# A change to a kernel

A Trainium2 kernel in Tile. Each change is traced through the code before it is run; then its result is given, and at the end why.

## The inputs

From the reference program:

~~~python
D_MODEL = 1024
BATCH = 1
SEQ = 256
DEPTH = 2
GRID_W = 64
CTX_LEN = 256
HEAD_DIM = 64
A_Q_HEADS = 8
A_KV_HEADS = 2
C_Q_HEADS = 8
C_KV_HEADS = 2
WINDOW = 128
BLOCK = 128
CONV_CH = D_MODEL // 2
CONV_K = 3
D_FF = 2816
N_BRANCH = 3
N_MOD = 9
ROPE_THETA = 10000.0
EPS = 1e-6
NEG_INF = -1e30
SCALE = HEAD_DIM ** -0.5
A_Q = A_Q_HEADS * HEAD_DIM
A_KV = A_KV_HEADS * HEAD_DIM
C_Q = C_Q_HEADS * HEAD_DIM
C_KV = C_KV_HEADS * HEAD_DIM
KV_SIZES = (A_KV, A_KV, C_KV, C_KV)
IN_SIZES = KV_SIZES + (A_Q, C_Q, CONV_CH, CONV_CH, CONV_CH)
KV_COLS = sum(KV_SIZES)
IN_COLS = sum(IN_SIZES)
kernel_name = 'hybrid_dit_parallel_mixers'
_drawn_inputs = setup_inputs
def setup_inputs(seed: int = 0) -> dict:
    key = jax.random.key(seed)
    ks = jax.random.split(key, 20)
    def nrm(k, shape, scale):
        return jax.random.normal(k, shape, jnp.float32) * scale
    return {
        'x': nrm(ks[0], (BATCH, SEQ, D_MODEL), 1.0),
        'c': nrm(ks[1], (BATCH, D_MODEL), 1.0),
        'ctx': nrm(ks[2], (BATCH, CTX_LEN, D_MODEL), 1.0),
        'c_ctx': nrm(ks[3], (D_MODEL,), 1.0),
        'w_ada': nrm(ks[4], (DEPTH, D_MODEL, N_MOD * D_MODEL), 0.5 * D_MODEL ** -0.5),
        'b_ada': nrm(ks[5], (DEPTH, N_MOD * D_MODEL), 0.02),
        'norm_g': 1.0 + nrm(ks[6], (DEPTH, 3, D_MODEL), 0.05),
        'ffn_w_gate': nrm(ks[7], (DEPTH, 2, D_MODEL, D_FF), D_MODEL ** -0.5),
        'ffn_w_up': nrm(ks[8], (DEPTH, 2, D_MODEL, D_FF), D_MODEL ** -0.5),
        'ffn_w_down': nrm(ks[9], (DEPTH, 2, D_FF, D_MODEL), D_FF ** -0.5),
        'w_in': nrm(ks[10], (DEPTH, D_MODEL, IN_COLS), D_MODEL ** -0.5),
        'qk_g': 1.0 + nrm(ks[11], (DEPTH, 4, HEAD_DIM), 0.05),
        'sink_a': nrm(ks[12], (DEPTH, A_Q_HEADS), 0.5),
        'conv_w': nrm(ks[13], (DEPTH, CONV_K, CONV_CH), CONV_K ** -0.5),
        'w_pa': nrm(ks[14], (DEPTH, A_Q, D_MODEL), A_Q ** -0.5),
        'w_pb': nrm(ks[15], (DEPTH, CONV_CH, D_MODEL), CONV_CH ** -0.5),
        'w_pc': nrm(ks[16], (DEPTH, C_Q, D_MODEL), C_Q ** -0.5),
        'w_gate': nrm(ks[17], (DEPTH, D_MODEL, N_BRANCH * D_MODEL), D_MODEL ** -0.5),
        'b_gate': nrm(ks[18], (DEPTH, N_BRANCH * D_MODEL), 0.02),
        'w_o': nrm(ks[19], (DEPTH, D_MODEL, D_MODEL), D_MODEL ** -0.5),
    }
def setup_inputs(seed=0):
    import zlib
    import numpy as np
    out = dict(_drawn_inputs(seed))
    spreads = {}
    factors = {'ctx': 2.978, 'qk_g': 8.0, 'sink_a': 8.0, 'b_gate': 8.0}
    for name, (base, spread) in spreads.items():
        noise = np.random.default_rng([zlib.crc32(name.encode()), seed]).standard_normal(out[name].shape)
        drawn = base * np.exp(spread * noise) if base else spread * noise
        out[name] = __import__('jax').numpy.asarray(drawn.astype(out[name].dtype))
    for name, factor in factors.items():
        out[name] = (out[name] * factor).astype(out[name].dtype)
    return out
~~~

## The kernel

This version passes the check below. Parts that the changes do not touch are left out, as marked.

~~~python
from contextlib import ExitStack
import concourse.bass as bass
from concourse import mybir
from concourse._compat import with_exitstack
F32 = mybir.dt.float32
F32R = mybir.dt.float32r
BF16 = mybir.dt.bfloat16
I32 = mybir.dt.int32
AF = mybir.ActivationFunctionType
ALU = mybir.AluOpType
AX = mybir.AxisListType
P = 128
D = 1024
KD = D // P
S = 256
T = 2 * S
DEPTH = 2
DFF = 2816
KF = DFF // P
NMOD = 9
NH = 8
HD = 64
CONV = 512
EPS = 1e-6
SCALE = HD ** -0.5
WB = 256
TAIL = 2
HEAD = 2
LAG_SQ, LAG_RSTD, LAG_MOD, LAG_QS, LAG_SM = 1.3, 2.0, 1.3, 6.5, 6.0
IDN, COS, SIN, MSK, BLK, CONST_COLS = 0, 128, 384, 640, 896, 898
class Queue:
    def __init__(self):
        self.now, self.count, self.steps = 0.0, 0, []
    def put(self, lag, tag, step):
        self.count += 1
        self.steps.append((self.now + lag, self.count, tag, step))
    def passed(self, span):
        self.now += span
        while self.steps and min(self.steps)[0] <= self.now:
            self.take(min(self.steps))
    def finish(self, *tags):
        while any(s[2] in tags for s in self.steps):
            self.take(min(s for s in self.steps if s[2] in tags))
    def take(self, step):
        self.steps.remove(step)
        step[3]()
@with_exitstack
def trunk(ctx, tc, x, c, ctxt, c_ctx, w_ada, b_ada, norm_g, ffn_w_gate, ffn_w_up, ffn_w_down,
          w_in, qk_g, sink_a, conv_w, w_pa, w_pb, w_pc, w_gate, b_gate, w_o, consts, out):
    nc = tc.nc
    const = ctx.enter_context(tc.tile_pool(name="const", bufs=1))
    act = ctx.enter_context(tc.tile_pool(name="act", bufs=1))
    rawp = ctx.enter_context(tc.tile_pool(name="rawp", bufs=3))
    wsp = ctx.enter_context(tc.tile_pool(name="wsp", bufs=3))
    small = ctx.enter_context(tc.tile_pool(name="small", bufs=2))
    acc_p = ctx.enter_context(tc.tile_pool(name="acc", bufs=4, space=bass.MemoryType.PSUM))
    aux_p = ctx.enter_context(tc.tile_pool(name="aux", bufs=4, space=bass.MemoryType.PSUM))
    def acc():
        return acc_p.tile([P, T], F32, tag="acc", name="acc")
    def aux():
        return aux_p.tile([P, T], F32, tag="aux", name="aux")
    def rows(ap):
        return ap.rearrange("(k p) -> k p", p=P)
    def load_rows(t, r0, ap, engine):
        k = ap.shape[0]
        engine.dma_start(out=t[r0:r0 + k, :], in_=ap)
        return r0 + k
    cst = const.tile([P, CONST_COLS], F32, name="cst")
    nc.sync.dma_start(out=cst[:, IDN:IDN + P], in_=consts[:, IDN:IDN + P])
    xp = ctx.enter_context(ExitStack())
    xin_p = xp.enter_context(tc.tile_pool(name="xin", bufs=2))
    xin = []
    for src in (x[0], ctxt[0]):
        t = xin_p.tile([P, 2, D], F32, tag="xin", name="xin")
# ... lines 75 to 77 left out
    ident = cst[:, IDN:IDN + P]
# ... lines 79 to 81 left out
    rb = xin_p.tile([P, P], F32, name="rb", bufs=1)
# ... lines 83 to 88 left out
    def vector_rows(i, engine):
        ri = xin_p.tile([P, P], F32, tag="rows", name="ri", bufs=2)
        r = load_rows(ri, 0, rows(b_ada[i]), engine)
        r = load_rows(ri, r, norm_g[i].rearrange("a (k p) -> (a k) p", p=P), engine)
        return ri, load_rows(ri, r, rows(b_gate[i]), engine)
    vl_rows = [vector_rows(0, nc.scalar)]
    ones = const.tile([P, P], F32, name="ones")
    nc.vector.memset(ones, 1.0)
    expo = const.tile([P, 4], F32, name="expo")
    nc.vector.memset(expo, -0.5)
    def transposed_rows(t, n, name):
        ps = aux()
        nc.tensor.transpose(ps[:, :n], t[:n, :], ident[:n, :n])
        v = const.tile([P, n], F32, name=name)
        nc.vector.tensor_copy(v, ps[:, :n])
        return v
    c32 = const.tile([P, KD, 32], F32, name="c32")
# ... lines 106 to 113 left out
    ident_b = const.tile([P, P], BF16, name="ident_b")
    mask_b = const.tile([P, 2, P], BF16, name="mask_b")
    sel = const.tile([P, 32], F32, name="sel")
    pick = const.tile([P, 2, 32], F32, name="pick")
    sink_t = const.tile([P, DEPTH, NH], F32, name="sink_t")
    nsink_t = const.tile([P, DEPTH, NH], F32, name="nsink_t")
    def load_rest():
        nc.sync.dma_start(out=cst[:, P:], in_=consts[:, P:])
        nc.sync.dma_start(
            out=sink_t.rearrange("p l h -> p (l h)"),
            in_=sink_a.rearrange("l h -> (l h)").unsqueeze(0).to_broadcast([P, DEPTH * NH]),
        )
        vl_rows.append(vector_rows(1, nc.sync))
    def make_rest():
        vl.append(transposed_rows(*vl_rows[1], "vl1"))
        nc.vector.tensor_copy(ident_b, ident)
        nc.vector.tensor_copy(mask_b, cst[:, MSK:MSK + 2 * P].rearrange("p (a b) -> p a b", a=2))
        nc.vector.memset(sel, 0.0)
        nc.vector.tensor_copy(sel[:, 0:2], blk2)
        nc.vector.memset(pick, 0.0)
        for v in range(2):
            nc.vector.memset(pick[:, v, v:v + 1], 1.0)
        nc.vector.tensor_scalar(out=nsink_t, in0=sink_t, scalar1=-1.0, scalar2=None, op0=ALU.mult)
    def b_ada_v(i, k0, n):
        return vl[i][:, k0:k0 + n]
    def norm_v(i, a):
        return vl[i][:, 72 + KD * a:72 + KD * (a + 1)]
    def b_gate_v(i, k):
        return vl[i][:, 96 + k:97 + k]
    def load(src, k0, kc, c0, ncols=WB):
        raw = rawp.tile([P, KD, WB], F32, tag="raw", name="raw")
        nc.sync.dma_start(
            out=raw[:, :kc, :ncols],
            in_=src[k0 * P:(k0 + kc) * P, c0:c0 + ncols].rearrange("(k p) f -> p k f", p=P),
        )
        return raw
    def split_w(raw, kc, cols):
        wh = wsp.tile([P, KD, P], F32R, tag="wh", name="wh")
        wl = wsp.tile([P, KD, P], F32R, tag="wl", name="wl")
        nc.scalar.activation(out=wh[:, :kc], in_=raw[:, :kc, cols], func=AF.Copy)
        nc.vector.tensor_tensor(
            out=wl[:, :kc], in0=raw[:, :kc, cols], in1=wh[:, :kc].bitcast(F32), op=ALU.subtract
        )
        return wh, wl
    def split_x(xh, xl, src):
        nc.scalar.activation(out=xh, in_=src, func=AF.Copy)
        nc.vector.tensor_tensor(out=xl, in0=src, in1=xh.bitcast(F32), op=ALU.subtract)
    queue = Queue()
    def mm_chunk(ps, w, x, k0, kc, kt, ts):
        wh, wl = w
        for k in range(kc):
            xh, xl = (t[:, ts] for t in x(k0 + k))
            first, last = k0 + k == 0, k0 + k == kt - 1
            nc.tensor.matmul(ps, wh[:, k, :], xh, start=first, stop=False)
            nc.tensor.matmul(ps, wh[:, k, :], xl, start=False, stop=False)
            nc.tensor.matmul(ps, wl[:, k, :], xh, start=False, stop=last)
            queue.passed(3 * (ts.stop - ts.start) / 2400)
    mods = {}
    ada_ps = {}
    def ada_start(i):
        mods[i] = const.tile([P, NMOD * KD, 2], F32, name=f"mods{i}")
    def ada_load(pool, i, a, kp):
        raw = pool.tile([P, KD, WB], F32, tag="adar", name="adar", bufs=6)
        c0 = a * D + kp * WB
        nc.sync.dma_start(out=raw, in_=w_ada[i][:, c0:c0 + WB].rearrange("(k p) f -> p k f", p=P))
        return raw
    def ada_part(raw, i, a, kp):
        ps = aux()
        for k in range(KD):
            r4 = raw[:, k].rearrange("p (m j r) -> p j m r", j=4, r=32)
            for j in range(4):
                nc.tensor.matmul(
                    ps[32 * j:32 * j + 32, :WB // 4], c32[:, k, :], r4[:, j], start=(k == 0), stop=(k == KD - 1)
                )
        ada_done(i, a, ps, 2 * kp, 2)
    def ada_done(i, a, ps, k0=0, n=KD):
        tt = small.tile([P, S], F32, tag="t1k", name="ada_t", bufs=2)
        nc.vector.transpose(out=tt[:, :32 * n], in_=ps[:, :32 * n])
        m = mods[i][:, KD * a + k0:KD * a + k0 + n, :]
        nc.vector.tensor_tensor(
            out=m, in0=tt[:, :32 * n].rearrange("p (m r) -> p m r", r=32)[:, :, 0:2],
            in1=b_ada_v(i, KD * a + k0, n).unsqueeze(2).to_broadcast([P, n, 2]), op=ALU.add,
        )
        if a % 3 == 1:
            nc.vector.scalar_tensor_tensor(
                out=m, in0=m, scalar=1.0,
                in1=norm_v(i, a // 3)[:, k0:k0 + n].unsqueeze(2).to_broadcast([P, n, 2]),
                op0=ALU.add, op1=ALU.mult,
            )
        elif a in (2, 8):
            nc.vector.tensor_scalar(out=m, in0=m, scalar1=0.5, scalar2=None, op0=ALU.mult)
    class Side:
        def __init__(self):
            self.todo, self.loaded, self.acc, self.full = [], [], None, None
        def load(self, pool):
            if self.todo:
                i, a, k = self.todo.pop(0)
                raw = pool.tile([P, D], F32, tag="adar", name="adar", bufs=2)
                nc.sync.dma_start(out=raw, in_=w_ada[i][k * P:(k + 1) * P, a * D:(a + 1) * D])
                self.loaded.append((i, a, k, raw))
        def add(self, pool):
            if not self.loaded:
                return
            i, a, k, raw = self.loaded.pop(0)
            if k == 0:
                self.acc = pool.tile([P, 2, D], F32, tag="adac", name="adac", bufs=1)
            for v in range(2):
                if k == 0:
                    nc.vector.tensor_scalar(
                        out=self.acc[:, v], in0=raw, scalar1=c32[:, k, v:v + 1], scalar2=None, op0=ALU.mult
                    )
                else:
                    nc.vector.scalar_tensor_tensor(
                        out=self.acc[:, v], in0=raw, scalar=c32[:, k, v:v + 1], in1=self.acc[:, v],
                        op0=ALU.mult, op1=ALU.add,
                    )
            if k == KD - 1:
                self.full = (i, a, self.acc)
        def rows(self):
            if self.full is None:
                return
            i, a, acc_t = self.full
            self.full = None
            ps = aux()
            for v in range(2):
                r4 = acc_t[:, v].rearrange("p (m j r) -> p j m r", j=4, r=32)
                for j in range(4):
                    nc.tensor.matmul(
                        ps[32 * j:32 * j + 32, :S], pick[:, v], r4[:, j], start=(v == 0), stop=(v == 1)
                    )
            ada_done(i, a, ps)
        def step(self, pool, n):
            for _ in range(n):
                self.rows()
                self.add(pool)
                self.load(pool)
        def flush(self, pool):
            while self.loaded or self.full:
                self.rows()
                self.add(pool)
    ada_side = Side()
    def mod_v(i, a, k, v):
        return mods[i][:, KD * a + k, v:v + 1]
    xT = act.tile([P, KD, T], F32, name="xT")
    ssq = act.tile([P, T], F32, name="ssq")
    def square(k, ts, fold):
        if k == 0:
            nc.scalar.activation(out=ssq[:, ts], in_=xT[:, k, ts], func=AF.Square)
            return None
        sq = small.tile([P, T], F32, tag="t2k", name="sq", bufs=4)[:, :ts.stop - ts.start]
        nc.scalar.activation(out=sq, in_=xT[:, k, ts], func=AF.Square)
        if fold is None:
            return sq
        fold.tensor_tensor(out=ssq[:, ts], in0=ssq[:, ts], in1=sq, op=ALU.add)
    def rsqrt(v, n):
        y = small.tile([P, 32], F32, tag="rs_y", name="rs_y")[:, :n]
        t = small.tile([P, 32], F32, tag="rs_t", name="rs_t")[:, :n]
        nc.vector.tensor_scalar(
            out=y.bitcast(I32), in0=v.bitcast(I32), scalar1=1, scalar2=None, op0=ALU.logical_shift_right
        )
        nc.vector.tensor_scalar(
            out=y.bitcast(I32), in0=y.bitcast(I32), scalar1=-1.0, scalar2=float(0x5F3759DF),
            op0=ALU.mult, op1=ALU.add,
        )
        for _ in range(3):
            nc.vector.scalar_tensor_tensor(out=t, in0=y, scalar=-0.5, in1=y, op0=ALU.mult, op1=ALU.mult)
            nc.vector.tensor_tensor(out=t, in0=t, in1=v, op=ALU.mult)
            nc.vector.scalar_tensor_tensor(out=y, in0=t, scalar=1.5, in1=y, op0=ALU.add, op1=ALU.mult)
        return y
    def new_h():
        return [act.tile([P, KD, T], F32R, tag=t, name=t) for t in ("hh", "hl")]
    def parts_of(h):
        return lambda k: (h[0][:, k], h[1][:, k])
    def rstd(sums):
        var = small.tile([P, 2], F32, tag="var", name="var")
        nc.vector.tensor_scalar(
            out=var, in0=sums, scalar1=1.0 / D, scalar2=EPS, op0=ALU.mult, op1=ALU.add
        )
        nc.gpsimd.tensor_tensor(out=var, in0=var, in1=expo[:, 0:2], op=ALU.pow)
        rr = small.tile([P, 2, P], F32, tag="t1k", name="rr", bufs=2)
        for t in range(2):
            nc.scalar.activation(out=rr[:, t, :], in_=ident, func=AF.Copy, scale=var[:, t:t + 1])
        return rr
    def spread_rows(rr):
        bc = aux()
        for t in range(2):
            nc.tensor.matmul(bc[:, t * P:(t + 1) * P], ones, rr[:, t, :], start=True, stop=True)
        return bc
    def norm(v, loose, i, a, h):
        st = aux()
        parts = [ssq[:, v * S:(v + 1) * S]] + loose
        for t in range(2):
            for e, sq in enumerate(parts):
                nc.tensor.matmul(
                    st[:, t:t + 1], sq[:, t * P:(t + 1) * P], ones[:, 0:1], start=(e == 0), stop=(e == len(parts) - 1)
                )
        rr = rstd(st[:, 0:2])
        ts = slice(v * S, (v + 1) * S)
        def spread():
            bc = spread_rows(rr)
            for e in range(KD // 2):
                queue.put(e * LAG_MOD, v, lambda k=2 * e: modulate(k, bc))
        def modulate(k, bc):
            u = small.tile([P, 2, S], F32, tag="t2k", name="u", bufs=4)
            nc.vector.tensor_tensor(
                out=u, in0=xT[:, k:k + 2, ts], in1=bc[:, :S].unsqueeze(1).to_broadcast([P, 2, S]), op=ALU.mult
            )
            scale, shift = ([mod_v(i, 3 * a + r, k + e, v) for e in range(2)] for r in (1, 0))
            nc.scalar.activation(out=u[:, 0], in_=u[:, 0], func=AF.Identity, scale=scale[0], bias=shift[0])
            nc.gpsimd.tensor_scalar(
                out=u[:, 1], in0=u[:, 1], scalar1=scale[1], scalar2=shift[1], op0=ALU.mult, op1=ALU.add
            )
            split_x(h[0][:, k:k + 2, ts], h[1][:, k:k + 2, ts], u)
        queue.put(LAG_RSTD, v, spread)
    def project(streams, tail, nm, chunk, i, a):
        plan = [(mb, streams) for mb in range(nm)]
        if len(streams) == 2 and tail is not None:
            plan = plan[:-TAIL] + [(mb, (v,)) for v in streams for mb in range(nm - TAIL, nm)]
        loose = {v: [] for v in streams}
        h = None
        for mb, st in plan:
            ts = slice(st[0] * S, (st[-1] + 1) * S)
            pm = chunk(mb, ts)
            for e in range(2):
                k = 2 * mb + e
                for v in st:
                    vs = slice(v * S, (v + 1) * S)
                    nc.vector.scalar_tensor_tensor(
                        out=xT[:, k, vs], in0=pm[e][:, vs], scalar=mod_v(i, a, k, v), in1=xT[:, k, vs],
                        op0=ALU.mult, op1=ALU.add,
                    )
                if tail is not None:
                    sq = square(k, ts, None if k == KD - 1 else nc.gpsimd)
                    if sq is not None:
                        loose[st[0]].append(sq)
            if tail is not None and mb == nm - 1:
                h = h or new_h()
                for v in st:
                    queue.put(LAG_SQ, v, lambda v=v: norm(v, loose[v], *tail, h))
        return h
    def ffn(i, f, h, streams, side, tail, first=None):
        x = parts_of(h)
        with tc.tile_pool(name="ffn", bufs=1) as fp:
            for f0, fn in ((0, 12), (12, 10)):
                g = [fp.tile([P, 12, T], F32R, tag=t, name=t) for t in ("gh", "gl")]
                for fb in range(0, fn, 2):
                    c0 = (f0 + fb) * P
                    given = f0 + fb == 0 and first is not None
                    if not given:
                        raws = [load(w[i, f], 0, KD, c0) for w in (ffn_w_gate, ffn_w_up)]
                    ws = []
                    parts = [(cc, streams) for cc in range(2)]
                    if f0 + fb == 0 and not given:
                        ws = [split_w(raw, KD, slice(0, P)) for raw in raws]
                        if len(streams) == 2:
                            parts = [(cc, (v,)) for v in streams for cc in range(HEAD)] + parts[HEAD:]
                    for cc, st in parts:
                        queue.finish(*st)
                        side(fp)
                        ts = slice(st[0] * S, (st[-1] + 1) * S)
                        fc = fb + cc
                        ps = first[cc] if given else [acc(), acc()]
                        for p, raw in () if given else zip(ps, raws):
                            w = ws.pop(0) if ws else split_w(raw, KD, slice(cc * P, (cc + 1) * P))
                            mm_chunk(p[:, ts], w, x, 0, KD, KD, ts)
                        sg = small.tile([P, T], F32, tag="t2k", name="sg", bufs=4)
                        nc.scalar.activation(out=sg[:, ts], in_=ps[0][:, ts], func=AF.Silu)
                        nc.vector.tensor_tensor(out=sg[:, ts], in0=ps[1][:, ts], in1=sg[:, ts], op=ALU.mult)
                        split_x(g[0][:, fc, ts], g[1][:, fc, ts], sg[:, ts])
                raws_d = {}
                def down(mb, ts, f0=f0, fn=fn, g=g, raws=raws_d):
                    if mb not in raws:
                        raws[mb] = fp.tile([P, 12, WB], F32, tag="rawd", name="rawd", bufs=2)
                        nc.sync.dma_start(
                            out=raws[mb][:, :fn],
                            in_=ffn_w_down[i, f][f0 * P:(f0 + fn) * P, mb * WB:(mb + 1) * WB].rearrange(
                                "(k p) f -> p k f", p=P),
                        )
                    pm = [acc(), acc()]
                    for k0 in (0, fn // 2):
                        side(fp)
                        for e in range(2):
                            w = split_w(raws[mb][:, k0:k0 + fn // 2], fn // 2, slice(e * P, (e + 1) * P))
                            mm_chunk(pm[e][:, ts], w, parts_of(g), k0, fn // 2, fn, ts)
                    return pm
                h = project(streams, tail if f0 else None, KD // 2, down, i, 6 * f + 2)
            ada_side.flush(fp)
        return h
    def mixer(i, h, streams, tail):
        both = len(streams) == 2
        n = S * len(streams)
        nt = n // P
        tl = slice(0, n)
        lat = slice(0, S)
        x = parts_of(h)
        with tc.tile_pool(name="mix", bufs=1) as mp, tc.tile_pool(name="mixt", bufs=2) as tp:
            kk = [mp.tile([P, 2, T], F32R, name=f"kk{b}") for b in range(2)]
            q2 = [mp.tile([P, 2, 4, P], F32R, name=f"q2{e}") for e in range(2)]
            for t in q2:
                nc.gpsimd.memset(t.bitcast(F32), 0.0)
            split_count = []
            vt = [mp.tile([P, 4, P], F32, name=f"vt{b}") for b in range(2)]
            rq = [mp.tile([P, 4, 4, 2], F32, name=f"rq{b}") for b in range(2)]
            def slot(dt=F32):
                return tp.tile([P, 4, T], dt, tag="slot", name="slot", bufs=7)
            def tmp():
                return tp.tile([P, T], F32, tag="tmp", name="tmp", bufs=3)
            def rope(dst, z):
                sh = tmp()
                nc.vector.stream_shuffle(
                    out=sh[:, lat], in_=z[:, lat], mask=list(range(16, 32)) + list(range(16))
                )
                nc.vector.tensor_tensor(out=sh[:, lat], in0=sh[:, lat], in1=sin_t, op=ALU.mult)
                nc.vector.tensor_tensor(out=z[:, lat], in0=z[:, lat], in1=cos_t, op=ALU.mult)
                nc.vector.tensor_tensor(out=dst, in0=z[:, lat], in1=sh[:, lat], op=ALU.add)
            zk, sqk = (slot().rearrange("p a (b s) -> p a b s", b=2) for _ in range(2))
            kT = slot()
            def keys(b, v, w):
                ts = slice(v * S, (v + 1) * S)
                pk = acc()
                mm_chunk(pk[:, ts], w, x, 0, KD, KD, ts)
                nc.scalar.activation(
                    out=zk[:, v, b], in_=pk[:, ts], func=AF.Copy, scale=qkg_v[:, i, 2 * b + 1:2 * b + 2]
                )
                nc.scalar.activation(out=sqk[:, v, b], in_=pk[:, ts], func=AF.Square)
                queue.put(LAG_SQ, "k", lambda: keys_rstd(b, v))
            def keys_rstd(b, v):
                st = aux()
                for t in range(2):
                    nc.tensor.matmul(
                        st[:, 2 * t:2 * t + 2], sqk[:, v, b, t * P:(t + 1) * P], blk2, start=True, stop=True
                    )
                var = small.tile([P, 4], F32, tag="vark", name="vark", bufs=4)
                nc.vector.tensor_scalar(
                    out=var, in0=st[:, 0:4], scalar1=1.0 / HD, scalar2=EPS, op0=ALU.mult, op1=ALU.add
                )
                nc.gpsimd.tensor_tensor(out=var, in0=var, in1=expo, op=ALU.pow)
                rr = sqk[:, v, b].rearrange("p (t j d) -> p t j d", t=2, j=2)
                nc.vector.tensor_copy(
                    rr, var.rearrange("p (t j) -> p t j", t=2).unsqueeze(3).to_broadcast([P, 2, 2, HD])
                )
                queue.put(LAG_RSTD, "k", lambda: keys_normed(b, v))
            def keys_normed(b, v):
                bc = aux()
                for t in range(2):
                    nc.tensor.matmul(
                        bc[:, t * P:(t + 1) * P], sqk[:, v, b, t * P:(t + 1) * P], ident, start=True, stop=True
                    )
                z = zk[:, v, b]
                if v == 0:
                    nc.vector.tensor_tensor(out=z, in0=z, in1=bc[:, lat], op=ALU.mult)
                    rope(kT[:, b, lat], z)
                else:
                    nc.vector.tensor_tensor(out=kT[:, b, S:T], in0=z, in1=bc[:, lat], op=ALU.mult)
                keys_left.remove((b, v))
                if not keys_left:
                    keys_split()
            def keys_split():
                k2 = slot(F32R)
                for b in range(2):
                    for j in range(2):
                        pr, po = (slice(HD * e, HD * (e + 1)) for e in (j, 1 - j))
                        split_x(kk[b][pr, j, :], k2[pr, b, :], kT[pr, b, :])
                        nc.gpsimd.dma_start(out=kk[b][po, j, :], in_=k2[pr, b, :])
            def values(b):
                pv = acc()
                mm_chunk(pv, split_w(raws[b], KD, slice(P, 2 * P)), x, 0, KD, KD, slice(0, T))
                zv = tmp()
                nc.scalar.activation(out=zv, in_=pv, func=AF.Copy)
                queue.put(LAG_SQ, "a", lambda: values_turned(b, zv))
            def values_turned(b, zv):
                tv = aux()
                for t in range(4):
                    nc.tensor.transpose(tv[:, t * P:(t + 1) * P], zv[:, t * P:(t + 1) * P], ident)
                nc.vector.tensor_copy(vt[b].rearrange("p t d -> p (t d)"), tv)
            raws = [load(w_in[i], 0, KD, b * WB) for b in range(2)]
            ws = [split_w(raws[b], KD, slice(0, P)) for b in range(2)]
            keys_left = [(b, v) for v in range(2) for b in range(2)]
            queue.finish(0)
            for b in range(2):
                keys(b, 0, ws[b])
            ws = [split_w(raws[b], KD, slice(0, P)) for b in range(2)]
            queue.finish(1)
            for b in range(2):
                keys(b, 1, ws[b])
            for b in range(2):
                values(b)
            qT, sqs, raw_q = {}, {}, {}
            def queries(b, cc):
# ... lines 503 to 505 left out
                if e == 0:
                    raw = rawp.tile([P, KD, WB], F32, tag="raw", name="raw")
                    for hf in range(2):
                        q0 = 512 + 512 * b + 256 * hf + 128 * pb
                        nc.sync.dma_start(
                            out=raw[:, :, hf * P:(hf + 1) * P],
                            in_=w_in[i][:, q0:q0 + P].rearrange("(k p) f -> p k f", p=P),
                        )
                    raw_q[b] = raw.rearrange("p k (h e d) -> p k h e d", h=2, e=2)
                wh = wsp.tile([P, KD, P], F32R, tag="wh", name="wh")
                wl = wsp.tile([P, KD, P], F32R, tag="wl", name="wl")
                w4 = [w.rearrange("p k (h d) -> p k h d", h=2) for w in (wh, wl)]
                nc.scalar.activation(out=w4[0], in_=raw_q[b][:, :, :, e, :], func=AF.Copy)
                nc.vector.tensor_tensor(
                    out=w4[1], in0=raw_q[b][:, :, :, e, :], in1=w4[0].bitcast(F32), op=ALU.subtract
                )
                pq = acc()
                mm_chunk(pq[:, tl], (wh, wl), x, 0, KD, KD, tl)
                g = qkg_v[:, i, 2 * b:2 * b + 1]
                zq = tmp()
                nc.scalar.activation(out=zq[:, lat], in_=pq[:, lat], func=AF.Copy, scale=g)
                if both:
                    nc.scalar.activation(out=qT[b][:, cc, S:T], in_=pq[:, S:T], func=AF.Copy, scale=g)
                nc.scalar.activation(out=sqs[b][:, cc, tl], in_=pq[:, tl], func=AF.Square)
                rope(qT[b][:, cc, lat], zq)
                if cc == 3:
                    queue.put(LAG_SQ, "a", lambda: queries_sums(b))
            def queries_sums(b):
                pst = aux()
                for cc in range(4):
                    nc.tensor.matmul(
                        pst[32 * cc:32 * cc + 32, tl], sel, sqs[b][:, cc, tl], start=True, stop=True
                    )
                sts = tmp()
                nc.scalar.activation(out=sts[:, tl], in_=pst[:, tl], func=AF.Copy)
                queue.put(LAG_SQ, "a", lambda: queries_rstd(b, sts))
            def queries_rstd(b, sts):
# ... lines 543 to 545 left out
                varq = small.tile([P, 32], F32, tag="varq", name="varq", bufs=1)
# ... lines 547 to 560 left out
            def queries_split(b, t):
                cols = slice(t * P, (t + 1) * P)
                qs = tp.tile([P, 2, 4, P], F32R, tag="qs", name="qs", bufs=2)
                ql = q2[len(split_count) % 2]
                split_count.append(t)
                for j in range(2):
                    pr, po = (slice(HD * e, HD * (e + 1)) for e in (j, 1 - j))
                    split_x(qs[pr, j], ql[pr, j], qT[b][pr, :, cols])
                    nc.gpsimd.dma_start(out=qs[po, j], in_=qs[pr, j])
                return qs, ql
            def keys_of(t):
                return (0, T) if t < 2 else (S, S)
            def softmax(b, t, j, qs):
# ... lines 574 to 576 left out
                sm = small.tile([P, 4], F32, tag="sm", name="sm")
                nm = small.tile([P, 4], F32, tag="nm", name="nm")
# ... lines 579 to 610 left out
                if b == 0:
                    es = small.tile([P, 4], F32, tag="es", name="es")
# ... lines 613 to 622 left out
            def turned(t, pe):
                pt = slot()
                for kc in range(keys_of(t)[1] // P):
                    px = aux()
                    for cc in range(4):
                        nc.tensor.transpose(
                            px[:, cc * P:(cc + 1) * P], pe[:, cc, kc * P:(kc + 1) * P], ident
                        )
                    nc.scalar.activation(out=pt[:, kc, :], in_=px, func=AF.Copy)
                return pt
# ... lines 633 to 647 left out
            def attend(at, j):
                pe = softmax(*blocks[at], j, units[at])
                queue.put(LAG_SM, "a", lambda: attended(at, j, pe))
# ... lines 651 to 702 left out
            def merge(br, o, w_p, parts=None):
                for mb in range(KD // 2):
                    rg = load(w_gate[i], 0, KD, br * D + mb * WB)
                    rp = rawp.tile([P, KD, WB], F32, tag="raw", name="raw")
# ... lines 707 to 718 left out
                    for e in range(2):
# ... lines 720 to 732 left out
                        else:
                            nc.vector.tensor_tensor(out=sg, in0=pp[:, tl], in1=sg, op=ALU.mult)
                            nc.vector.tensor_tensor(out=mg, in0=mg, in1=sg, op=ALU.add)
                        if parts is not None:
                            if m % 4 == 0:
                                parts.append([slot(F32R), slot(F32R)])
                            mh, ml = parts[m // 4]
                            split_x(mh[:, m % 4, tl], ml[:, m % 4, tl], mg)
            merge(1, ob, w_pb[i])
            parts = []
            for b in range(2):
                o = [slot(F32R), slot(F32R)]
                split_x(o[0][:, :, tl], o[1][:, :, tl], qT[b][:, :, tl])
                merge(2 * b, o, (w_pa, w_pc)[b][i], parts if b else None)
            raws = {}
            def output(mb, ts):
                if mb not in raws:
                    raws[mb] = load(w_o[i], 0, KD, mb * WB)
                pm = [acc(), acc()]
                for e in range(2):
                    mm_chunk(
                        pm[e][:, ts], split_w(raws[mb], KD, slice(e * P, (e + 1) * P)),
                        lambda k: (parts[k // 4][0][:, k % 4], parts[k // 4][1][:, k % 4]), 0, KD, KD, ts,
                    )
                return pm
            return project(streams, tail, KD // 2, output, i, 5)
    h = new_h()
    ada_start(0)
    wb0 = (ffn_w_gate[0, 0], ffn_w_up[0, 0])
    raw0 = [rawp.tile([P, KD, WB], F32, tag="raw", name="raw") for _ in range(2)]
    adar = {}
    def load_half(hf):
        for raw, w in zip(raw0, wb0):
            nc.sync.dma_start(
                out=raw[:, 4 * hf:4 * hf + 4],
                in_=w[4 * hf * P:4 * (hf + 1) * P, 0:WB].rearrange("(k p) f -> p k f", p=P),
            )
    for kp in range(KD // 2):
# ... lines 771 to 774 left out
    junk = xin_p.tile([P, D], F32, name="junk", bufs=1)
    un = []
    for v in range(2):
        ss = xin_p.tile([P, 2], F32, tag="ss", name="ss")
        for t in range(2):
            nc.scalar.activation(out=junk, in_=xin[v][:, t, :], func=AF.Square, accum_out=ss[:, t:t + 1])
        for kp in range(KD // 2):
            ps = aux()
            for e in range(2):
                for t in range(2):
                    k = 2 * kp + e
                    c0 = e * S + t * P
                    nc.tensor.transpose(ps[:, c0:c0 + P], xin[v][:, t, k * P:(k + 1) * P], ident)
            to = xT[:, 2 * kp:2 * kp + 2, v * S:(v + 1) * S]
            of = ps.rearrange("p (e s) -> p e s", e=2)
            if v == 0:
                nc.vector.tensor_copy(to, of)
            else:
                nc.scalar.activation(out=to, in_=of, func=AF.Copy)
        bc = spread_rows(rstd(ss))
        if v == 0:
            vl.append(transposed_rows(*vl_rows[0], "vl0"))
        for kp in range(KD // 2):
            u = xin_p.tile([P, 2, S], F32, tag="xu", name="xu", bufs=8)
            nc.vector.tensor_tensor(
                out=u, in0=xT[:, 2 * kp:2 * kp + 2, v * S:(v + 1) * S],
                in1=bc[:, :S].unsqueeze(1).to_broadcast([P, 2, S]), op=ALU.mult,
            )
            un.append(u)
    first = [[acc() for _ in range(2)] for _ in range(2)]
    ws0 = {}
    def split_half(p, hf):
        wh, wl = (
            wsp.tile([P, KD, P], F32R, tag=t, name=t).rearrange("p k f -> p (k f)").rearrange(
                "p (k f) -> p k f", k=4)
            for t in ("wh", "wl")
        )
        split_x(wh, wl, raw0[p][:, 4 * hf:4 * hf + 4])
        ws0[p] = wh, wl
    for kp in range(KD // 2):
        for a in (1, 0):
# ... lines 816 to 818 left out
        for v in range(2):
            u = un[v * KD // 2 + kp]
            ts = slice(v * S, (v + 1) * S)
            hh, hl = (t[:, 2 * kp:2 * kp + 2, ts] for t in h)
            for e in range(2):
                scale, shift = (mod_v(0, r, 2 * kp + e, v) for r in (1, 0))
                nc.scalar.activation(out=hh[:, e], in_=u[:, e], func=AF.Identity, scale=scale, bias=shift)
                nc.vector.tensor_scalar(
                    out=u[:, e], in0=u[:, e], scalar1=scale, scalar2=shift, op0=ALU.mult, op1=ALU.add
                )
            nc.vector.tensor_tensor(out=hl, in0=u, in1=hh.bitcast(F32), op=ALU.subtract)
        if kp % 2 == 0:
            for p in range(2):
                split_half(p, kp // 2)
        for k in (2 * kp, 2 * kp + 1):
            for cc in range(2):
                for p in range(2):
                    wh, wl = (t[:, k % 4, cc * P:(cc + 1) * P] for t in ws0[p])
                    ps = first[cc][p]
                    nc.tensor.matmul(ps, wh, h[0][:, k], start=(k == 0), stop=False)
                    nc.tensor.matmul(ps, wh, h[1][:, k], start=False, stop=False)
                    nc.tensor.matmul(ps, wl, h[0][:, k], start=False, stop=(k == KD - 1))
    make_rest()
    xp.close()
    ada_side.todo = [(0, a, k) for a in range(2, NMOD) for k in range(KD)]
    def side(first, end, *per):
        calls = []
        def run(pool):
            n = len(calls)
            calls.append(0)
            if first <= n < end:
                ada_side.step(pool, per[n % len(per)])
        return run
    for i in range(DEPTH):
        last = i == DEPTH - 1
        st = (0,) if last else (0, 1)
        if last:
            assert not ada_side.todo
            ada_side.todo = [(i, a, k) for a in range(5, NMOD) for k in range(KD)]
        h = ffn(
            i, 0, h, (0, 1), side(4, 34, 1, 2) if i else side(4, 34, 2), (i, 1), None if i else first
        )
        if last:
            assert not ada_side.todo
        h = mixer(i, h, st, (i, 2))
        if not last:
            ada_start(i + 1)
            ada_side.todo = [(i + 1, a, k) for a in range(5) for k in range(KD)]
        h = ffn(i, 1, h, st, side(4, 34, 1, 2), None if last else (i + 1, 0))
    with tc.tile_pool(name="xout", bufs=1) as op:
        for t in range(2):
            ot = op.tile([P, D], F32, name=f"ot{t}")
            for g in range(2):
                ps = aux()
                for e in range(4):
                    k = 4 * g + e
                    nc.tensor.transpose(ps[:, e * P:(e + 1) * P], xT[:, k, t * P:(t + 1) * P], ident)
                if t == 0:
                    nc.vector.tensor_copy(ot[:, g * 512:(g + 1) * 512], ps)
                else:
                    nc.scalar.activation(out=ot[:, g * 512:(g + 1) * 512], in_=ps, func=AF.Copy)
            nc.sync.dma_start(out=out[0, t * P:(t + 1) * P, :], in_=ot)
def shape_constants():
    import numpy as np
    cst = np.zeros((P, CONST_COLS), np.float32)
    cst[:, IDN:IDN + P] = np.eye(P, dtype=np.float32)
    half = HD // 2
    inv = np.float32(10000.0) ** (-np.arange(0, half, 2, dtype=np.float32) / np.float32(half))
    tok = np.arange(S)
    row, col = (tok // 64).astype(np.float32), (tok % 64).astype(np.float32)
    for p in range(P):
        d = p % HD
        ang = (row if d < half else col) * inv.astype(np.float32)[d % 16]
        sign = np.float32(-1.0 if d % half < 16 else 1.0)
        cst[p, COS:COS + S] = np.cos(ang)
        cst[p, SIN:SIN + S] = sign * np.sin(ang)
        cst[p, BLK + p // HD] = 1.0
    q, k = np.arange(P)[:, None], np.arange(P)[None, :]
    cst[:, MSK:MSK + P] = np.where(k > q, np.float32(-1e30), np.float32(0))
    cst[:, MSK + P:MSK + 2 * P] = np.where(q > k, np.float32(-1e30), np.float32(0))
    return cst
_INS = ["x", "c", "ctx", "c_ctx", "w_ada", "b_ada", "norm_g", "ffn_w_gate", "ffn_w_up", "ffn_w_down",
        "w_in", "qk_g", "sink_a", "conv_w", "w_pa", "w_pb", "w_pc", "w_gate", "b_gate", "w_o"]
def kernel(**inputs):
    import numpy as _np
    import concourse.bacc as _bacc
    import concourse.tile as _tile
    from concourse.bass_utils import run_bass_kernel_spmd as _run
    nc = _bacc.Bacc("TRN2", target_bir_lowering=False, num_devices=1)
    arrays, args = {}, []
    for name in _INS:
        a = _np.ascontiguousarray(inputs[name])
        arrays[f"in_{name}_dram"] = a
        args.append(nc.dram_tensor(f"in_{name}_dram", a.shape, mybir.dt.from_np(a.dtype), kind="ExternalInput").ap())
    cst = shape_constants()
    arrays["consts_dram"] = cst
    args.append(nc.dram_tensor("consts_dram", cst.shape, F32, kind="ExternalInput").ap())
    args.append(nc.dram_tensor("out_0_dram", (1, S, D), F32, kind="ExternalOutput").ap())
    with _tile.TileContext(nc) as tc:
        trunk(tc, *args)
    r = _run(nc, [arrays], core_ids=[0])
    return r.results[0]["out_0_dram"]
~~~

## The check

Each version is built for the chip and then run in the instruction-level simulator with its race detector on. The run must end, and the outputs must be finite and agree with the reference within bounds. A version can fail by a data race, a semaphore race, a deadlock, NaN or inf, wrong values, a read of memory that it has not written, or a refusal by the build. The simulator fills memory that was never written with NaN and refuses most reads of bytes that still belong to an earlier tile. Tile gives a tile its slot at its first write; tiles of one tag take their slots in the order in which the code first writes them, while other ready work may be reordered; a deadlock over slots is found when the kernel is built. The race detector takes semaphore waits and drains, with what follows from them, as order. Queue order serves between TensorE's matmuls and transposes, except in the row-tile case below; on another engine it does not order a compute instruction's write after an earlier compute instruction's read, whatever the distance. It also counts as data races, when nothing orders them, two engines on one PSUM bank and 32-partition quadrant, reads included; two matmuls from different row tiles of one tiling mode into one bank and quadrant; and two Pool instructions in which different Q7 cores both read or both write the same 16 partitions, the cores being counted from each operand's start partition. A wait on an engine's compute instruction covers its earlier compute instructions. Most reads of SBUF or PSUM bytes last written under another tensor's name are refused, padding included.

## Change 1, to the kernel above

~~~diff
--- before.py
+++ after.py
@@ -315,17 +315,31 @@
                 queue.put(e * LAG_MOD, v, lambda k=2 * e: modulate(k, bc))
         def modulate(k, bc):
             u = small.tile([P, 2, S], F32, tag="t2k", name="u", bufs=4)
-            nc.vector.tensor_tensor(
-                out=u, in0=xT[:, k:k + 2, ts], in1=bc[:, :S].unsqueeze(1).to_broadcast([P, 2, S]), op=ALU.mult
-            )
-            scale, shift = ([mod_v(i, 3 * a + r, k + e, v) for e in range(2)] for r in (1, 0))
-            nc.scalar.activation(out=u[:, 0], in_=u[:, 0], func=AF.Identity, scale=scale[0], bias=shift[0])
-            nc.gpsimd.tensor_scalar(
-                out=u[:, 1], in0=u[:, 1], scalar1=scale[1], scalar2=shift[1], op0=ALU.mult, op1=ALU.add
-            )
-            split_x(h[0][:, k:k + 2, ts], h[1][:, k:k + 2, ts], u)
+            hh, hl = (t[:, k:k + 2, ts] for t in h)
+            for e in range(2):
+                scale, shift = (mod_v(i, 3 * a + r, k + e, v) for r in (1, 0))
+                nc.vector.scalar_tensor_tensor(
+                    out=u[:, e], in0=xT[:, k + e, ts], scalar=scale, in1=bc[:, :S], op0=ALU.mult, op1=ALU.mult
+                )
+                nc.scalar.activation(out=hh[:, e], in_=u[:, e], func=AF.Identity, bias=shift)
+            for e in range(2):
+                nc.vector.scalar_tensor_tensor(
+                    out=hl[:, e], in0=u[:, e], scalar=mod_v(i, 3 * a, k + e, v), in1=hh[:, e].bitcast(F32),
+                    op0=ALU.add, op1=ALU.subtract,
+                )
         queue.put(LAG_RSTD, v, spread)
-    def project(streams, tail, nm, chunk, i, a):
+    def to_tokens(mb):
+        ps = aux()
+        for t in range(2):
+            for e in range(2):
+                c0 = t * WB + e * P
+                nc.tensor.transpose(ps[:, c0:c0 + P], xT[:, 2 * mb + e, t * P:(t + 1) * P], ident)
+        ot = small.tile([P, 2, WB], F32, tag="t2k", name="ot", bufs=4)
+        nc.vector.tensor_copy(ot, ps.rearrange("p (t f) -> p t f", t=2))
+        nc.sync.dma_start(
+            out=out[0][:, mb * WB:(mb + 1) * WB].rearrange("(t p) f -> p t f", p=P), in_=ot
+        )
+    def project(streams, tail, nm, chunk, i, a, done=None):
         plan = [(mb, streams) for mb in range(nm)]
         if len(streams) == 2 and tail is not None:
             plan = plan[:-TAIL] + [(mb, (v,)) for v in streams for mb in range(nm - TAIL, nm)]
@@ -346,11 +360,43 @@
                     sq = square(k, ts, None if k == KD - 1 else nc.gpsimd)
                     if sq is not None:
                         loose[st[0]].append(sq)
+            if done is not None:
+                if mb == nm - 1:
+                    queue.finish("o")
+                    done(mb)
+                else:
+                    queue.put(LAG_SQ, "o", lambda mb=mb: done(mb))
             if tail is not None and mb == nm - 1:
                 h = h or new_h()
                 for v in st:
                     queue.put(LAG_SQ, v, lambda v=v: norm(v, loose[v], *tail, h))
         return h
+    def split_part(raw, hf):
+        wh, wl = (
+            wsp.tile([P, KD, P], F32R, tag=t, name=t).rearrange("p k f -> p (k f)").rearrange(
+                "p (k f) -> p k f", k=KD // 2)
+            for t in ("wh", "wl")
+        )
+        split_x(wh, wl, raw[:, 4 * hf:4 * hf + 4])
+        return wh, wl
+    def products(ps, w, x, k, cc, ts):
+        wh, wl = (t[:, k % 4, cc * P:(cc + 1) * P] for t in w)
+        xh, xl = (t[:, ts] for t in x(k))
+        nc.tensor.matmul(ps[:, ts], wh, xh, start=(k == 0), stop=False)
+        nc.tensor.matmul(ps[:, ts], wh, xl, start=False, stop=False)
+        nc.tensor.matmul(ps[:, ts], wl, xh, start=False, stop=(k == KD - 1))
+        queue.passed(3 * (ts.stop - ts.start) / 2400)
+    def head_unit(pss, raws, x, ts):
+        ws = [split_part(raw, 0) for raw in raws]
+        for k in range(4):
+            for cc in range(2):
+                for p in range(2):
+                    products(pss[cc][p], ws[p], x, k, cc, ts)
+        for p in range(2):
+            w = split_part(raws[p], 1)
+            for k in range(4, KD):
+                for cc in range(2):
+                    products(pss[cc][p], w, x, k, cc, ts)
     def ffn(i, f, h, streams, side, tail, first=None):
         x = parts_of(h)
         with tc.tile_pool(name="ffn", bufs=1) as fp:
@@ -363,17 +409,23 @@
                         raws = [load(w[i, f], 0, KD, c0) for w in (ffn_w_gate, ffn_w_up)]
                     ws = []
                     parts = [(cc, streams) for cc in range(2)]
-                    if f0 + fb == 0 and not given:
+                    made = {}
+                    if given:
+                        made = {(cc, streams): first[cc] for cc in range(2)}
+                    elif f0 + fb == 0 and len(streams) == 2:
                         ws = [split_w(raw, KD, slice(0, P)) for raw in raws]
-                        if len(streams) == 2:
-                            parts = [(cc, (v,)) for v in streams for cc in range(HEAD)] + parts[HEAD:]
+                        parts = [(cc, (v,)) for v in streams for cc in range(HEAD)] + parts[HEAD:]
+                    elif f0 + fb == 0:
+                        pss = [[acc() for _ in range(2)] for _ in range(2)]
+                        made = {(cc, streams): pss[cc] for cc in range(2)}
+                        head_unit(pss, raws, x, slice(streams[0] * S, streams[-1] * S + S))
                     for cc, st in parts:
                         queue.finish(*st)
                         side(fp)
                         ts = slice(st[0] * S, (st[-1] + 1) * S)
                         fc = fb + cc
-                        ps = first[cc] if given else [acc(), acc()]
-                        for p, raw in () if given else zip(ps, raws):
+                        ps = made.get((cc, st)) or [acc(), acc()]
+                        for p, raw in () if made else zip(ps, raws):
                             w = ws.pop(0) if ws else split_w(raw, KD, slice(cc * P, (cc + 1) * P))
                             mm_chunk(p[:, ts], w, x, 0, KD, KD, ts)
                         sg = small.tile([P, T], F32, tag="t2k", name="sg", bufs=4)
@@ -396,7 +448,10 @@
                             w = split_w(raws[mb][:, k0:k0 + fn // 2], fn // 2, slice(e * P, (e + 1) * P))
                             mm_chunk(pm[e][:, ts], w, parts_of(g), k0, fn // 2, fn, ts)
                     return pm
-                h = project(streams, tail if f0 else None, KD // 2, down, i, 6 * f + 2)
+                h = project(
+                    streams, tail if f0 else None, KD // 2, down, i, 6 * f + 2,
+                    to_tokens if f0 and tail is None else None,
+                )
             ada_side.flush(fp)
         return h
     def mixer(i, h, streams, tail):
@@ -865,19 +920,6 @@
             ada_start(i + 1)
             ada_side.todo = [(i + 1, a, k) for a in range(5) for k in range(KD)]
         h = ffn(i, 1, h, st, side(4, 34, 1, 2), None if last else (i + 1, 0))
-    with tc.tile_pool(name="xout", bufs=1) as op:
-        for t in range(2):
-            ot = op.tile([P, D], F32, name=f"ot{t}")
-            for g in range(2):
-                ps = aux()
-                for e in range(4):
-                    k = 4 * g + e
-                    nc.tensor.transpose(ps[:, e * P:(e + 1) * P], xT[:, k, t * P:(t + 1) * P], ident)
-                if t == 0:
-                    nc.vector.tensor_copy(ot[:, g * 512:(g + 1) * 512], ps)
-                else:
-                    nc.scalar.activation(out=ot[:, g * 512:(g + 1) * 512], in_=ps, func=AF.Copy)
-            nc.sync.dma_start(out=out[0, t * P:(t + 1) * P, :], in_=ot)
 def shape_constants():
     import numpy as np
     cst = np.zeros((P, CONST_COLS), np.float32)
~~~

### Trace

1. Diff, in order.
   - `modulate`: the vector multiply, the scalar/gpsimd affine and `split_x` become, per `e`, a DVE `scalar_tensor_tensor` into `u[:, e]`, an ACT Identity with bias into `hh[:, e]`, then a DVE `scalar_tensor_tensor` into `hl[:, e]`. Buffers: tag `t2k`, `xT`, `bc` (aux PSUM), `h`.
   - `to_tokens(mb)`: four transposes into one aux bank, a copy to `ot` (`t2k`, 2 KiB), a DMA to `out`.
   - `project`: new `done`, queue tag "o".
   - `split_part`, `products`, `head_unit`: new; tags `wh`/`wl`, four `acc` banks, reads of `x(k)`.
   - `ffn`: `made` replaces `first[cc] if given`; a single-stream non-given head calls `head_unit`.
   - The last `project` receives `to_tokens`; the `xout` block is removed.

2. `modulate` arithmetic. The old form was (xT·bc)·scale + shift. The new `u` is (xT·scale)·bc, `hh` is u + shift rounded to F32R, and `hl` is (u + shift) − hh. These are the same values up to rounding. The shift index `3 * a + 0` appears as `mod_v(i, 3 * a, k + e, v)` and agrees with `r = 0`. The generator yields scale first (r=1), then shift.

3. `modulate` legality. Does any DVE instruction take two PSUM tensors? The first takes `xT` (SBUF) and `bc[:, :S]` (PSUM), with a [P,1] SBUF scalar. The second takes two SBUF tensors and a scalar, all starting at partition 0. The Trainium skill's PSUM page permits one PSUM tensor input on VectorE. `u` is written by DVE, read by ACT and read by DVE, all through tracked tile accesses, so Tile supplies the semaphores. The gpsimd instruction that went away took only its own waits with it. Closed.

4. `to_tokens` indices. For mb=0, c0 takes 0, 128 (t=0) and 256, 384 (t=1). The source is `xT[:, 0 or 1, t*128...]`. Then `ot[p, t, e*128+f]` holds token t*128+p and feature e*128+f. The DMA target `out[0][:, 0:256]` viewed as p t f is the same mapping. For mb=3 the features are 768..1023 from blocks 6 and 7. All 1024 columns are covered once. The PSUM bank is 2 KiB: 4·128·4 bytes, exactly one bank.

5. Are all token writes issued, and after the final `xT` update? `done` is set only for `f0` nonzero and `tail is None`, which is i=1, f=1, f0=12. The update of `xT[:, k, vs]` for both e precedes the put. mb=0,1,2 are queued at 1.3 under "o"; at mb=3 `queue.finish("o")` empties them and `done(3)` runs directly. Queue tuples compare on time and then on the unique count, so a string tag beside an integer tag is never compared. The transposes land between matmuls of an open group but in another bank, and the PSUM page ties `first_mm` clearing to the written bank only. Closed.

6. `t2k` slots. There are four of 2 KiB, and `ot` is the same size. With `tail is None` no `sq` tiles are held there, and each `ot` is freed after its DMA. No cycle is seen.

7. `made` keys. Given case: `(0, (0, 1))` and `(1, (0, 1))`, with `parts` carrying the same tuple. Single stream: `(0, (0,))` and `(1, (0,))`. For fb=2 onward `made` is `{}`, so fresh `acc()` tiles and `zip(ps, raws)` are used. For two streams `made` stays empty and the old path runs. The number of `side` calls is unchanged, so the two asserts see the same counts.

8. `head_unit` weights. `split_part` reshapes [P, 8, 128] to [P, 4, 256], 1024 elements per partition either way. `raw[:, 0:4]` and `raw[:, 4:8]` match it. Tag `wh` has three slots: two for the first halves, one for p=0's second half, and p=1's second half reuses the first slot once the k=0..3 matmuls finish, all of which are traced earlier. The four `acc` tiles fill the four acc buffers, whose previous users in `project` were already read. Starts fall at k=0 and stops at k=7, each in its own bank. Closed.

9. Who writes `x` before `head_unit` reads it? The only caller that takes this branch is `ffn(1, 1, h, (0,), ...)`. Its `h` is returned by `mixer` through `project(streams, tail, KD // 2, output, i, 5)` with tail (1, 2). At mb=3, `h = h or new_h()` makes new `hh`/`hl` tiles, and then `queue.put(LAG_SQ, v, lambda v=v: norm(...))` only enqueues the normalisation, due 1.3 later. Neither tile has been written at that point.

10. Does anything drain tag 0 between there and the first product? `project` returns at once and `mixer` leaves its pools. The main loop only builds `side` and calls `ffn`; `load` and `split_part` do not touch the queue. In `ffn` the call `head_unit(pss, raws, x, ...)` stands above `for cc, st in parts:`, and `queue.finish(*st)` is inside that loop. In the earlier code only the weight loads and `split_w(raw, ...)`, which do not read `h`, stood before that finish. So nothing drains it.

11. First trips by hand, with ts = 0:256 and `queue.passed(3 * 256 / 2400)` = 0.32 per product.
    - k=0, cc=0, p=0: `x(0)` gives `hh[:, 0]` and `hl[:, 0]`. Three matmuls are traced reading them before any queue step is taken.
    - The four products of k=0 reach 1.28, below 1.3, so even `norm` is not traced.
    - The first product of k=1 reaches 1.6. `norm` is traced there and puts `spread` 2.0 later, at 3.6.
    - By 3.6 about eleven or twelve products have been issued: k=1 is complete and k=2 mostly so. Only then does `modulate(0)` write `hh[:, 0:2]` and `hl[:, 0:2]`.
    - `modulate` for blocks 2,3 is due 1.3 after that, near 4.9, while k=3 products begin after sixteen products, near 5.1. The later blocks may be written in time, but k=0, 1 and 2 are not.

12. Could Tile reorder the reads behind the writes? Dependencies follow the traced access history, so a write traced after a read becomes a write after that read, which pins the wrong order. There is no earlier write of these tiles to wait on. The bytes under tags `hh`/`hl` (bufs=1) last held the h consumed by the layer-1 mixer, under an earlier tile.

13. Could the branch go unexecuted? DEPTH is 2, and at i=1 `st = (0,)`. With f0 + fb = 0, `first` None and `len(streams)` 1, the `elif f0 + fb == 0` branch is taken on every run.

14. Weighing. `modulate`, the token output, the weight halves and the keys all close. The reads in `head_unit` of `h[0][:, 0]` and `h[1][:, 0]` precede the tiles' first write on every schedule. The simulator refuses most reads of bytes never written or still belonging to an earlier tile. The forecast is a failure by reading an unwritten tile. A build that objects earlier, because the tile has no slot when first read, is a lesser possibility.

Verdict before the run: it reads memory that it has not written, or goes out of bounds (chance of passing: 3 in 100).

### Result

The version read memory that it had not written, or went out of bounds.

~~~text
RuntimeError: Attempt to read data for sbuf tensor hh_15836 (id: 1740) accessed memory that's potentially conflicting with
  - hh_12421 (line 284, id: 1363)
~~~

## Trying a fix

Steps 9 to 11 found it: `hh_15836` is the `hh` tile from `new_h()`, read by `head_unit` before `modulate` writes it, while `hh_12421` is the earlier owner of those bytes. The repair must drain `streams` before `head_unit`; its first halves alone leave later blocks to the queue's timing.

~~~diff
--- before.py
+++ after.py
@@ -417,4 +417,5 @@
                         parts = [(cc, (v,)) for v in streams for cc in range(HEAD)] + parts[HEAD:]
                     elif f0 + fb == 0:
+                        queue.finish(*streams)
                         pss = [[acc() for _ in range(2)] for _ in range(2)]
                         made = {(cc, streams): pss[cc] for cc in range(2)}
~~~

`queue.finish(*streams)` runs `norm`, then `spread`, then all four `modulate` steps, since each puts its successor under tag 0. All eight blocks of both tiles are then written before `products` reads them. The later finish in the loop finds nothing. No tile or bank is added. The remaining risk is code that the stopped run never reached: the head's reused `wh` and `wl` slots and `to_tokens`; steps 4 to 8 hold there, so a pass is likely. Chance of passing: 92 in 100.

The patched version passed the check.

The run confirms that draining the queue before `head_unit` removes the refused read; the patched version was not run on a chip. It cures the fault and gives up tracing the first weight halves ahead of the drained steps. Draining inside `head_unit`, after those halves and before the first product, would also serve, so "must drain `streams` before `head_unit`" is too strict. The forecast's "steps 4 to 8 hold there" is false for step 5: `queue.finish("o")` at mb=3 finds nothing to empty.

## Why change 1 failed

The deciding rule, that most reads of bytes that still belong to an earlier tile are refused, comes from the check and the message. Before the change, only weight loads and `split_w`, which read no `h`, stood ahead of `queue.finish(*st)`. By the code, a chip would be harmed too (not run): the matmuls traced ahead of the `modulate` steps would silently take the stale activations of the older `hh` and `hl`.

The trace in hindsight. The forecast was right. Steps 9 and 10 decided it.

Step 11 has false counts. `spread` and `modulate(0)` run after the twelfth product, at 3.84. "near 4.9": `modulate(2)` is put from 3.84, so it is due at 5.14 and runs after product seventeen. "k=3 products begin after sixteen products": they begin after twelve; sixteen ends k=3. "The later blocks may be written in time": for p=0, products 17 to 24 read k=4 to 7, while `modulate(4)` follows product 21 and `modulate(6)` product 25, so all eight blocks are read too early at least once.

Step 5 is also wrong that `queue.finish("o")` at mb=3 empties the steps of mb=0, 1 and 2. Each chunk of the last `project` passes 20 · 0.32 = 6.4, more than the lag of 1.3, so each of those steps is taken during the next chunk's matmuls. Its conclusion stands, and the patched version's pass agrees with it.

The result settles step 14's doubt: the simulator objected, not the build.

To carry over. When a change moves a read ahead of a `queue.finish`, check whether what it reads is written by steps still waiting in that Python queue, since Tile orders accesses as traced and cannot supply a write traced later.
